# A change to a kernel

A Trainium2 kernel in raw Bass for eight cores. Each change is traced through the code before it is run; then its result is given, and at the end why.

## The inputs

From the reference program:

~~~python
D_MODEL = 2048
BATCH = 1
SEQ = 256
DEPTH = 1
GRID_W = 64
CTX_LEN = 256
CHUNK = 64
EPS = 1e-6
A_HEADS = 16
A_DK = 128
A_DV = 128
A_KW = A_HEADS * A_DK
A_VW = A_HEADS * A_DV
B_HEADS = 4
B_DK = 256
B_DV = 512
B_KW = B_HEADS * B_DK
B_VW = B_HEADS * B_DV
B_RANK = 16
GATE_NORMALIZER = 16.0
IN_COLS = (A_KW, A_VW, A_KW, A_KW, A_VW, B_KW, B_KW, B_VW, B_RANK, B_RANK, B_VW, D_MODEL, D_MODEL)
N_IN = sum(IN_COLS)
kernel_name = 'hgrn2_gla_parallel_prefix_dit_block'
_drawn_inputs = setup_inputs
def setup_inputs(seed: int = 0) -> dict:
    key = jax.random.key(seed)
    ks = jax.random.split(key, 20)
    f32 = jnp.float32
    nrm = lambda k, shape, s: jax.random.normal(k, shape, f32) * s
    return {
        'x': nrm(ks[0], (BATCH, SEQ, D_MODEL), 1.0),
        'c': nrm(ks[1], (BATCH, D_MODEL), 1.0),
        'ctx': nrm(ks[2], (BATCH, CTX_LEN, D_MODEL), 1.0),
        'c_ctx': nrm(ks[3], (D_MODEL,), 1.0),
        'w_ada': nrm(ks[4], (DEPTH, D_MODEL, 3 * D_MODEL), 0.5 * D_MODEL ** -0.5),
        'b_ada': nrm(ks[5], (DEPTH, 3 * D_MODEL), 0.01),
        'norm_g': 1.0 + nrm(ks[6], (DEPTH, D_MODEL), 0.1),
        'w_in': nrm(ks[7], (DEPTH, D_MODEL, N_IN), D_MODEL ** -0.5),
        'hgrn_lb_logits': nrm(ks[8], (DEPTH + 1, 2 * A_KW), 0.5),
        'gla_w_gk': nrm(ks[9], (DEPTH, 2, B_RANK, B_KW), B_RANK ** -0.5),
        'gla_b_gk': nrm(ks[10], (DEPTH, 2, B_KW), 0.1),
        'hgrn_onorm_g': 1.0 + nrm(ks[11], (DEPTH, A_VW), 0.1),
        'gla_onorm_g': 1.0 + nrm(ks[12], (DEPTH, B_VW), 0.1),
        'w_pa': nrm(ks[13], (DEPTH, A_VW, D_MODEL), A_VW ** -0.5),
        'w_pb': nrm(ks[14], (DEPTH, B_VW, D_MODEL), B_VW ** -0.5),
        'w_out': nrm(ks[15], (DEPTH, D_MODEL, D_MODEL), D_MODEL ** -0.5),
        'final_norm_g': 1.0 + nrm(ks[16], (D_MODEL,), 0.1),
    }
def setup_inputs(seed=0):
    import zlib
    import numpy as np
    out = dict(_drawn_inputs(seed))
    spreads = {}
    factors = {'ctx': 2.765,
     'c_ctx': 4.201,
     'b_ada': 7.567,
     'gla_w_gk': 3.548,
     'gla_b_gk': 8.0,
     'hgrn_onorm_g': 5.324,
     'gla_onorm_g': 5.276}
    for name, (base, spread) in spreads.items():
        noise = np.random.default_rng([zlib.crc32(name.encode()), seed]).standard_normal(out[name].shape)
        drawn = base * np.exp(spread * noise) if base else spread * noise
        out[name] = __import__('jax').numpy.asarray(drawn.astype(out[name].dtype))
    for name, factor in factors.items():
        out[name] = (out[name] * factor).astype(out[name].dtype)
    return out
~~~

## The kernel

This version passes the check below. Parts that the changes do not touch are left out, as marked.

~~~python
from contextlib import ExitStack
import numpy as np
import concourse.bass as bass
import concourse.mybir as mybir
from concourse.bass_utils import run_bass_kernel_spmd
F32 = mybir.dt.float32
F32R = mybir.dt.float32r
U32 = mybir.dt.uint32
ALU = mybir.AluOpType
ACT = mybir.ActivationFunctionType
CORES = 8
P = 128
D = 2048
KT = D // P
SEQ = 256
CTX = 256
GRID_W = 64
HALF_W = GRID_W // 2
OWN = SEQ // CORES
MID = 128
EITHER = SEQ - OWN - MID
SLOTS = SEQ + CTX
CTX0 = MID + EITHER
OWN0 = CTX0 + CTX
TILES = SLOTS // P
OWN_P = OWN0 % P
SIDE_BY_SIDE = ((slice(0, CTX0), slice(0, CTX0)), (slice(CTX0, SEQ), slice(OWN0, SLOTS)),
                (slice(SEQ, SLOTS), slice(CTX0, OWN0)))
LATENT_TILES = (0, 1, 3)
LATENTS = SEQ // P
A_HEADS = 16
B_HEADS = 4
B_DK = 256
B_TILES = B_HEADS * B_DK // P
HALF = SEQ // 2
RANK = 16
RPARTS = 3
EPS = 1e-6
GATE_NORMALIZER = 16.0
CH = D // 4
UNIT = 2048
A_LEVELS = OWN.bit_length() - 1
B_LEVELS = HALF.bit_length() - 1
RING = 5
LATE_RING = 8
SPARE = 5
SPARE_SLOT = RING + LATE_RING
SUMS = 4
FF_L = SLOTS - MID
NB = B_TILES * HALF
GROUPS = (("mod0", 16), ("mod1", 16), ("bq", 8), ("aq", 16), ("bg", 16), ("gate", 16), ("mb", 16), ("ag", 16),
          ("ma", 16), ("bv", 16), ("pb", 16), ("ai", 16), ("pa", 16), ("out", 16))
M_BANK = dict(zip([name for name, _ in GROUPS], (0, 1, 0, 1, 0, 1, 0, 1, 0, 1, 1, 0, 1, 0)))
M_BEFORE = {name: [M_BANK[n] for n, _ in GROUPS[:i]].count(M_BANK[name]) for i, (name, _) in enumerate(GROUPS)}
M_UNITS = [(name, kt) for name, n in GROUPS for kt in range(n)]
_MA, _PB = M_UNITS.index(("ma", 0)), M_UNITS.index(("pb", 0))
M_UNITS[_MA:_PB] = M_UNITS[_MA:_MA + KT // 2] + M_UNITS[_MA + KT:_PB] + M_UNITS[_MA + KT // 2:_MA + KT]
FIRST_UNIT = {name: M_UNITS.index((name, 0)) for name, _ in GROUPS}
LAST_UNIT = {name: M_UNITS.index((name, n - 1)) for name, n in GROUPS}
M_HEAD = FIRST_UNIT["aq"]
K_STEPS = B_TILES + 2 * A_HEADS
OUT_STEP = 3
LEV_STEP = OUT_STEP + B_TILES
UNPERM_STEP = LEV_STEP + B_LEVELS + 2
G_STEP = UNPERM_STEP + 1
G_PER_STEP = 3
G_STEPS = -(-KT // G_PER_STEP)
def units_in(k):
    return 4 if G_STEP <= k < G_STEP + G_STEPS else 3
STEP_UNITS, _u = [], M_HEAD
for _k in range(K_STEPS):
    STEP_UNITS.append(list(range(_u, _u + units_in(_k))))
    _u += len(STEP_UNITS[-1])
REST_UNITS = list(range(_u, len(M_UNITS)))
LEFT = FIRST_UNIT["ai"] - _u
LEFT_PER_LEVEL = -(-LEFT // (A_LEVELS + 1))
KEY_HALVES = B_TILES // 2
HALVES_AT = [KT + i for i in (4, 7, 10, 12, 14, 16, 18, 19)]
KEYS_COME = [KT + i for i in (1, 7, 11, 16)]
STREAM, USED_UP = [], []
for _i in range(M_HEAD):
    STREAM += [("K", KEYS_COME.index(_i))] if _i in KEYS_COME else []
    STREAM.append(("M", _i))
    USED_UP += [(None, ("K", HALVES_AT.index(_i) // 2))] if _i in HALVES_AT[::2] else []
    USED_UP.append((None, ("M", _i)))
STREAM.append(("K", KEY_HALVES))
for _k in range(K_STEPS):
    if _k < B_TILES and _k % 2:
        STREAM.append(("K", KEY_HALVES + (_k + 1) // 2))
    elif _k > B_TILES:
        STREAM.append(("K", _k))
    if _k < B_TILES and _k % 2 == 0:
        USED_UP.append((None, ("K", KEY_HALVES + _k // 2)))
    elif _k >= B_TILES:
        USED_UP.append((None, ("K", _k)))
    for _u in STEP_UNITS[_k]:
        STREAM.append(("M", _u))
        if _u == STEP_UNITS[-1][1]:
            USED_UP.append((RING, ("L", KT // 4 - 1)))
        USED_UP.append((None, ("M", _u)))
# ... lines 101 to 105 left out
PARTS_EARLY = sum(u < 2 * KT for u in HALVES_AT)
AT = {what: n for n, what in enumerate(STREAM)}
def places():
    def m_units(name):
        return [("M", FIRST_UNIT[name] + i) for i in range(KT)]
    freed = [(slot, None) for slot in range(RING)] + USED_UP
    low = [(RING + i, ("L", 4 * i + 3)) for i in range(LATE_RING // 2)]
    scores = [(SPARE_SLOT + i, ("S", i == SPARE - 1)) for i in range(2, SPARE)]
    left = [(None, ("M", i)) for i in REST_UNITS[:LEFT]]
    freed += low[1:2] + left + scores + low[2:]
    for turn in range(KT + 2):
        if turn < KT and turn % 4 == 3:
            freed.append((RING + LATE_RING // 2 + turn // 4, ("T", turn)))
        if turn >= 2:
            freed.append((None, m_units("ai")[turn - 2]))
    freed += [(None, what) for what in m_units("pa") + m_units("out")]
    found, fills = [], [0] * (SPARE_SLOT + SPARE)
    for n in range(len(STREAM)):
        slot, what = freed[n]
        if slot is None:
            assert AT[what] < n
            slot = found[AT[what]][0]
        found.append((slot, fills[slot], what))
        fills[slot] += 1
    return found
PLACES = places()
def end_step(name):
    return [LAST_UNIT[name] in units for units in STEP_UNITS].index(True)
def splits(k):
    if k <= B_TILES:
        return [B_TILES + 1 + k] if k else []
    return [2 * k, 2 * k + 1] if k < K_STEPS else []
EARLY = 12
EARLY_STEP = B_TILES + 2 * EARLY + 1
BATCHES = ((0, EARLY), (EARLY, A_HEADS))
def side_steps(k):
    todo = []
    if k == 0:
        todo += [("bqT",), ("rankT",)]
    if k == 1:
        todo.append(("rankP",))
    if 2 <= k < B_TILES + 2:
        todo += [("pm", k - 2), ("z", k - 2)]
    if 1 <= k <= B_TILES:
        todo.append(("tp", k - 1))
    if OUT_STEP + 2 <= k <= LEV_STEP and (k - OUT_STEP) % 2 == 0:
        todo.append(("outT", (k - OUT_STEP) // 2 - 1))
    if OUT_STEP <= k < LEV_STEP:
        todo.append(("out", k - OUT_STEP))
    if LEV_STEP <= k <= LEV_STEP + B_LEVELS:
        todo.append(("lev", k - LEV_STEP))
    if k == UNPERM_STEP - 1:
        todo.append(("ownT",))
    if k == UNPERM_STEP:
        todo.append(("unperm",))
    if G_STEP <= k < G_STEP + G_STEPS:
        todo += [("g", i) for i in range(G_PER_STEP * (k - G_STEP), min(KT + 1, G_PER_STEP * (k - G_STEP + 1)))]
    if EARLY_STEP <= k <= EARLY_STEP + A_LEVELS:
        todo.append(("alev", 0, k - EARLY_STEP))
    if k == end_step("aq") + 2:
        todo.append(("aqT",))
    if k == end_step("bv") + 2:
        todo.append(("obT",))
    if k >= B_TILES + 2 and k % 2 == 0:
        todo.append(("score", (k - B_TILES - 2) // 2))
    if k >= B_TILES + 3 and k % 2:
        todo.append(("scT", (k - B_TILES - 3) // 2))
    return todo
LAST_STEPS = [("score", A_HEADS - 1), ("scT", A_HEADS - 1)] + [("alev", 1, i) for i in range(A_LEVELS + 1)] + \
             [("ga", kt) for kt in range(KT + 1)] + [("oaT",), ("yT",), ("fold",)]
ALL_STEPS = [[("modT", 0), ("modT", 1)]] + [side_steps(k) for k in range(K_STEPS)] + [LAST_STEPS]
SHARED = {"pm": slice(0, SEQ), "outT": slice(SEQ, SEQ + P), "out": slice(SEQ + P, SEQ + 2 * P)}
SIGNALS = {[t for t in todo if t[0] in SHARED][-1] for todo in ALL_STEPS if any(t[0] in SHARED for t in todo)}
def bank_uses():
    uses, count = {}, dict.fromkeys("tbgakl", 0)
    def add(key, bank):
        uses[key] = (bank, count[bank])
        count[bank] += 1
    for todo in ALL_STEPS:
        shared = [t for t in todo if t[0] in SHARED]
        for step in todo:
            kind = step[0]
            if kind in SHARED:
                if step == shared[0]:
                    add(step, "t" if step == ("outT", B_HEADS - 1) else "b")
                uses[step] = uses[shared[0]]
                continue
# ... lines 193 to 211 left out
USE = bank_uses()
QUERIES = [("bqT",), ("aqT",)]
def strided(ap, offset, dims):
    return bass.AP(tensor=ap.tensor, offset=ap.offset + offset, ap=[list(ap.ap[0])] + [list(d) for d in dims])
class Carve:
    def __init__(self, tensor):
        self.tensor, self.at = tensor, 0
    def take(self, n, rows=P):
        self.at += n
        assert self.at <= self.tensor.shape[1], (self.at, self.tensor.shape)
        return self.tensor[0:rows, self.at - n:self.at]
def build_program():
    nc = bass.Bass("TRN2", target_bir_lowering=False)
    def dram(name, shape, dt=F32, kind="ExternalInput"):
        return nc.dram_tensor(name, list(shape), dt, kind=kind).ap()
# ... lines 227 to 246 left out
    B_GATE, B_GAIN, A_GAIN, X_OWN, FINAL = range(5)
    with ExitStack() as stack:
        def sb(name, shape, dt=F32, on=stack):
            return on.enter_context(nc.sbuf_tensor(name, list(shape), dt))
        def sem(name):
            return stack.enter_context(nc.semaphore(name))
        banks = [stack.enter_context(nc.psum_tensor(f"bank{i}", [P, CH], F32)) for i in range(8)]
# ... lines 254 to 300 left out
        y_acc, x_own, fin_row = mb_s, bg_s, ag_s
        small = Carve(sb("small", [P, CH + P + (2 + TILES) * B_HEADS * OWN + (A_HEADS + B_TILES) * OWN]))
        m_tmp, fold = small.take(CH), small.take(P)
        sc_own, sc_other = small.take(B_HEADS * OWN), small.take(B_HEADS * OWN)
        ada_cols = small.take(TILES * B_HEADS * OWN)
        sc_b = ada_cols.rearrange("p (t n) -> p t n", t=TILES)
        qA, qB = small.take(A_HEADS * OWN), small.take(B_TILES * OWN)
# ... lines 308 to 388 left out
        def arrived(eng, what):
            slot, before, _ = PLACES[AT[what]]
            eng.wait_ge(raw_here[slot], 16 * (before + 1))
            return raw[slot]
        def bank_free(pe, key):
            bank, before = USE[key]
            if before:
                pe.wait_ge(bank_read[bank], before)
            return ps[bank]
        def bank_filled(eng, key):
            bank, before = USE[key]
            eng.wait_ge(bank_done[bank], before + 1)
            return ps[bank]
        def after_read(eng, key):
            bank, before = USE[key]
            eng.wait_ge(bank_read[bank], before + 1)
        def done_of(key):
            return bank_done[USE[key][0]]
        def read_of(key):
            return bank_read[USE[key][0]]
        def group_filled(eng, name):
            eng.wait_ge(m_used, LAST_UNIT[name] + 1)
            return ps_m[M_BANK[name]]
        def group_read(name):
            return m_read[M_BANK[name]]
        def queries_here(eng, name):
            eng.wait_ge(m_read[M_BANK[name]], M_BEFORE[name] + 1)
        def low_of(eng, t):
            return eng.tensor_tensor(sc_lo[:, t, :], sc_a[:, t, :], sc_hi[t].bitcast(F32), ALU.subtract)
        def ones(n):
            return strided(one_col, 0, [[0, n]])
        def pair_dims(s, n, offset=0):
            return [[s + offset, 2], [2 * s, n], [1, s]]
        SUM_LEVEL, LOW_LEVEL = 2, 4
        block = stack.enter_context(nc.Block())
        @block.sync
        def _(sp):
            for n, (slot, _, content) in enumerate(PLACES):
                if content is not None:
                    was, j = content
                    if was == "M":
# ... lines 430 to 448 left out
        CONSTS, LATE_CONSTS = 4, 6
# ... lines 450 to 454 left out
            def own_hidden(part):
                at = slice(part * KT // 2, (part + 1) * KT // 2)
                pool.wait_ge(h32_done, (part + 1) * KT // 2)
                pool.tensor_copy(h_own[:, at, :], xT[:, at, OWN0:SLOTS]).then_inc(own_done, 1)
# ... lines 459 to 496 left out
        def _(pe):
            def group_unit(u):
                name, kt = M_UNITS[u]
                bank = ps_m[M_BANK[name]]
                if kt == 0:
                    if M_BEFORE[name]:
                        pe.wait_ge(m_read[M_BANK[name]], M_BEFORE[name])
                    if name in ("mod0", "mod1", "gate"):
                        pe.wait_ge(c_act_done, 1)
                    elif name == "bv":
                        for k in (KT - 2, KT - 1):
                            after_read(pe, ("gM", k))
                    elif name in ("pb", "pa", "out"):
                        after_read(pe, ({"pb": "obT", "pa": "oaT", "out": "yT"}[name],))
                    elif name == "bq":
                        pe.wait_ge(own_done, 1)
                    elif name != "ai":
                        pe.wait_ge(own_done, 2)
                elif name == "bq" and kt == KT // 4:
                    pe.wait_ge(own_done, 2)
                w = arrived(pe, ("M", u))
                if name == "ai":
                    after_read(pe, ("gaM", kt))
                    for i in range(4):
                        for j in range(4):
                            head = 4 * j + i
                            mm = pe.matmul(bank[j * OWN:(j + 1) * OWN, i * P:(i + 1) * P],
                                           g_a[kt % SUMS][:, head * OWN:(head + 1) * OWN], w[:, head * P:(head + 1) * P],
                                           start=kt == 0 and i == 0, stop=kt == KT - 1, skip_group_check=True)
                elif name == "bq":
                    for part in range(2):
                        k = 2 * kt + part
                        at = part * (UNIT // 2)
                        for j in range(4):
                            mm = pe.matmul(bank[j * OWN:(j + 1) * OWN, 0:B_DK], h_own[:, k, :],
                                           w[:, at + j * B_DK:at + (j + 1) * B_DK], start=k == 0, stop=k == KT - 1)
                else:
                    for j in range(4):
                        if name in ("mod0", "mod1"):
                            lhs = c32[:, kt, :]
                        elif name == "gate":
                            lhs = strided(cc_act, kt, [[0, OWN]])
                        elif name == "bv":
                            lhs = g_b[:, kt, j * OWN:(j + 1) * OWN]
                        elif name in ("pb", "pa", "out"):
                            at = (kt % 4) * P + (kt // 4) * OWN
                            lhs = o_t[:, at:at + OWN]
                        else:
                            lhs = h_own[:, kt, :]
                        mm = pe.matmul(bank[j * OWN:(j + 1) * OWN, :], lhs, w[:, j * CH:(j + 1) * CH],
                                       start=kt == 0, stop=kt == KT - 1)
                mm.then_inc(m_used, 1)
            def turn_quarters(key, count, n=4):
                pe.wait_ge(tmp_ready, count)
                bank = ps_m[M_BANK[key[0][:2]]] if key in QUERIES else bank_free(pe, key)
                for i in range(n):
                    mm = pe.transpose(bank[:, i * P:(i + 1) * P], m_tmp[:, i * P:(i + 1) * P], ident[:, :])
                mm.then_inc(q_turned if key in QUERIES else done_of(key), 1)
# ... lines 555 to 567 left out
            def hidden_turned(kind, kt):
                key = (kind + "T", kt)
                pe.wait_ge(sum_ready if kind == "g" else tail_sum, kt + 1)
                bank = bank_free(pe, key)
                h_sum = h_sum_b[kt % G_PER_STEP] if kind == "g" else h_sum_a[:, kt, :]
                for t in range(TILES):
                    mm = pe.transpose(bank[:, t * P:(t + 1) * P], h_sum[:, t * P:(t + 1) * P], ident[:, :])
                mm.then_inc(done_of(key), 1)
            def weighted_sum(kind, kt):
                key = (kind + "M", kt)
                after_read(pe, (kind + "T", kt))
                bank = bank_free(pe, key)
                for t in range(TILES):
                    mm = pe.matmul(bank[:, 0:P], hT[kt % 2][:, t * P:(t + 1) * P], sc_b[:, t, :], start=t == 0,
                                   stop=t == TILES - 1)
                mm.then_inc(done_of(key), 1)
            def side(step):
                kind, i = step[0], (step[1] if len(step) > 1 else None)
                if kind in ("bqT", "aqT", "obT", "oaT", "yT"):
# ... lines 587 to 628 left out
                elif kind == "out":
# ... lines 630 to 636 left out
                    if step in SIGNALS:
                        mm.then_inc(done_of(step), 1)
                elif kind in ("outT", "ownT", "scT"):
                    after_read(pe, {"outT": lambda: ("out", 2 * i + 1), "ownT": lambda: ("lev", B_LEVELS),
                                    "scT": lambda: ("score", i)}[kind]())
                    bank = bank_free(pe, step)
                    src = sc_turn if kind == "scT" else own_turn
                    mm = pe.transpose(bank[:, SHARED.get(kind, slice(0, P))], src[:, :], ident[:, :])
                    if step in SIGNALS or kind != "outT":
                        mm.then_inc(done_of(step), 1)
                elif kind == "lev":
# ... lines 648 to 650 left out
                    for d in range(2):
                        for head in range(B_HEADS):
                            m = 2 * head + d
                            mm = pe.matmul(bank[head * OWN:(head + 1) * OWN, 0:P], q[:, m * OWN:(m + 1) * OWN],
# ... lines 655 to 695 left out
            def key_half(n, dst, half, first_slot=0):
                pe.wait_ge(lo_done, n + 1)
                for i in range(KT // 2):
                    kt = half * (KT // 2) + i
                    if n == 0:
                        pe.wait_ge(h_done, kt + 1)
                    hi, lo = w_hi[n % 2][:, i * P:(i + 1) * P], w_lo[n % 2][:, i * P:(i + 1) * P]
                    pe.matmul(dst, hi, h_hi[:, kt, first_slot:SLOTS], start=n < 2 * B_TILES and i == 0 or kt == 0,
                              stop=False)
                    pe.matmul(dst, hi, h_lo[:, kt, first_slot:SLOTS], start=False, stop=False)
                    mm = pe.matmul(dst, lo, h_hi[:, kt, first_slot:SLOTS], start=False,
                                   stop=n < 2 * B_TILES and i == KT // 2 - 1 or kt == KT - 1)
                mm.then_inc(half_used, 1)
            def rank_half(part):
                pe.wait_ge(wr_here, 16)
                pe.wait_ge(h_hi_done, (part + 1) * KT // 2)
                for kt in range(part * KT // 2, (part + 1) * KT // 2):
                    j = kt % 4
                    mm = pe.matmul(ps["a"][j * 2 * RANK:(j + 1) * 2 * RANK, :], wr_raw[:, kt * 2 * RANK:(kt + 1) * 2 * RANK],
                                   xT[:, kt, :], start=kt < 4, stop=kt >= KT - 4)
                mm.then_inc(rank_done, 1)
            XT_AT = 8
            for u in range(HALVES_AT[-1] + 1):
                if u in HALVES_AT:
                    n = HALVES_AT.index(u)
                    if n >= 2:
                        pe.wait_ge(part_done, n - 1)
                    else:
                        pe.wait_ge(xT_read, KT)
                    key_half(n, ps_k[n % 2][:, :], 0)
                    if n == 0:
                        rank_half(0)
                group_unit(u)
                for kt in range(2 * (u - XT_AT), 2 * (u - XT_AT) + 2):
                    if 0 <= kt < KT:
                        if kt == 0:
                            pe.wait_ge(consts, 16 * CONSTS)
                            pe.wait_ge(xn_done, TILES)
                        if kt >= 2:
                            pe.wait_ge(xT_read, kt - 1)
                        for t in range(TILES):
                            mm = pe.transpose(ps_k[kt % 2][:, t * P:(t + 1) * P], xs[:, t, kt * P:(kt + 1) * P],
                                              ident[:, :])
                        mm.then_inc(xT_done, 1)
                if u in (KT, 2 * KT):
                    turn_quarters(("modT", u // KT - 1), u // KT)
            rest = list(range(HALVES_AT[-1] + 1, M_HEAD))
            for u in rest[:2]:
                group_unit(u)
            rank_half(1)
            for u in rest[2:]:
                group_unit(u)
            pe.wait_ge(late_consts, 16 * LATE_CONSTS)
            pe.wait_ge(part_done, B_TILES)
            def decays_of(k):
                for step in side_steps(k):
                    if step[0] == "z":
                        side(step)
            for k in range(K_STEPS):
                bank = ps_k[k % 2]
                first_slot = MID if k >= B_TILES and (k - B_TILES) % 2 == 0 else 0
                dst = bank[:, 0:SLOTS - first_slot]
                if 2 <= k < B_TILES + 2:
                    pe.wait_ge(bk_read, k - 1)
                elif k >= B_TILES + 2:
                    pe.wait_ge(k_read, k - B_TILES - 1)
                if k < B_TILES:
                    key_half(B_TILES + k, dst, 1)
                    for n, u in enumerate(STEP_UNITS[k]):
                        if n == len(STEP_UNITS[k]) - 1:
                            decays_of(k)
                        group_unit(u)
                else:
                    for half in range(2):
                        key_half(2 * k + half, dst, half, first_slot)
                        if half == 0:
                            decays_of(k)
                    for u in STEP_UNITS[k]:
                        group_unit(u)
                for step in side_steps(k):
                    if step[0] != "z":
                        side(step)
            hidden_turned("ga", 0)
            side(("score", A_HEADS - 1))
            side(("scT", A_HEADS - 1))
            for i in range(A_LEVELS + 1):
                if i == 0:
                    pe.wait_ge(k_read, 2 * A_HEADS)
                side(("alev", 1, i))
                for u in REST_UNITS[:LEFT][LEFT_PER_LEVEL * i:LEFT_PER_LEVEL * (i + 1)]:
                    group_unit(u)
                if i == SUM_LEVEL:
                    pe.wait_ge(sc_hi_done, TILES - 1)
                    weighted_parts(0, range(TILES - 1), False)
                    hidden_turned("ga", 1)
            weighted_parts(1, range(TILES - 1), False)
            ai0 = FIRST_UNIT["ai"]
            pe.wait_ge(sc_done, 1)
            pe.wait_ge(sc_low_done, TILES - 1)
            for kt in range(1, KT + 2):
                if 2 <= kt < KT:
                    hidden_turned("ga", kt)
                if kt <= KT:
                    weighted_parts(kt - 1, range(TILES - 1 if kt <= 2 else 0, TILES), True)
                if kt >= 2:
                    group_unit(ai0 + kt - 2)
            side(("oaT",))
            for kt in range(KT):
                group_unit(FIRST_UNIT["pa"] + kt)
            side(("yT",))
            for kt in range(KT):
                group_unit(FIRST_UNIT["out"] + kt)
            side(("fold",))
        @block.scalar
        def _(act):
            act.dma_start(cc, cc_d).then_inc(c_here, 16)
            for t in range(TILES):
                act.dma_start(xs[:, t, :], x_d[t]).then_inc(x_here[t], 16)
            def split_hi(n):
                k, half = divmod(n, 2)
                w = arrived(act, ("K", k))
                if n >= 2:
                    act.wait_ge(half_used, n - 1)
                act.activation(w_hi[half][:, :], w[:, half * (UNIT // 2):(half + 1) * (UNIT // 2)],
                               ACT.Copy).then_inc(hi_done, 1)
            def inverse_root(dst, src, width):
                act.drain()
                act.activation(dst, src, ACT.Ln, bias=eps_col, scale=1.0 / width)
                act.drain()
                act.activation(dst, dst, ACT.Exp, scale=-0.5).then_inc(rstd_done, 1)
# ... lines 826 to 843 left out
            def hidden_hi(kt):
                act.activation(xT[:, kt, CTX0:OWN0], xT[:, kt, CTX0:OWN0], ACT.Identity,
                               scale=mod[:, 1, 1, kt:kt + 1], bias=mod[:, 0, 1, kt:kt + 1])
                act.wait_ge(h32_done, kt + 1)
                act.drain()
                act.activation(h_hi[:, kt, :], xT[:, kt, :], ACT.Copy).then_inc(h_hi_done, 1)
            def keys_part(n):
                act.wait_ge(half_used, n + 1)
                if n == 0:
                    act.wait_ge(rank_done, 1)
                act.activation(k_part[n], ps_k[n % 2][:, :], ACT.Copy).then_inc(part_done, 1)
# ... lines 855 to 895 left out
            def keys_in(k):
                act.drain()
                bank = ps_k[k % 2]
                act.wait_ge(half_used, 2 * k + 2)
                i = k - B_TILES
                n = SLOTS if i % 2 else FF_L
                if i >= 2:
                    act.wait_ge(kk_read, i - 1)
                act.activation(kk[i % 2][:, 0:n], bank[:, 0:n], ACT.Sigmoid, scale=-1.0).then_inc(k_read, 1)
                act.drain().then_inc(sig_ready, 1)
            def turned_quarters(key, dst, heads, per, scale=1.0):
                act.drain()
                act.wait_ge(q_turned, QUERIES.index(key) + 1)
                name = key[0][:2]
                bank = ps_m[M_BANK[name]]
                act.activation(strided(dst, 0, [[OWN, per], [per * OWN, 4], [1, OWN]]),
                               strided(bank[:, :], 0, [[P, per], [OWN, 4], [1, OWN]]), ACT.Copy,
                               scale=scale).then_inc(group_read(name), 1)
# ... lines 914 to 933 left out
            def decays_exp(m, d):
                act.wait_ge(lf_ready, 2 * m + d + 1)
                at = (1 - d) * NB + m * HALF
                act.activation(fOB[:, at:at + HALF], fB[d][:, 0:HALF], ACT.Exp, scale=-1.0 / GATE_NORMALIZER)
                act.activation(fB[d][:, HALF:SEQ], fB[d][:, HALF:SEQ], ACT.Exp, scale=sel[:, 2 + d:3 + d])
                act.activation(fB[d][:, SEQ:SLOTS], fB[d][:, SEQ:SLOTS], ACT.Exp,
                               scale=-1.0 / GATE_NORMALIZER).then_inc(f_ready, 1)
            def side(step):
                act.drain()
                kind, i = step[0], (step[1] if len(step) > 1 else None)
                if kind == "bqT":
                    turned_quarters(step, qB, B_HEADS, 2, float(B_DK) ** -0.5)
                elif kind == "aqT":
                    turned_quarters(step, qA, A_HEADS, 4)
                elif kind in ("obT", "oaT", "yT"):
                    bank = bank_filled(act, step)
                    act.activation(o_t, bank[:, :], ACT.Copy).then_inc(read_of(step), 1)
                elif kind == "rankT":
                    bank = bank_filled(act, step)
                    act.activation(strided(r_tok, 0, [[RPARTS * 2 * RANK, TILES], [2 * RANK, RPARTS], [1, 2 * RANK]]),
                                   strided(bank[:, :], 0, [[2 * RANK, TILES], [0, RPARTS], [1, 2 * RANK]]),
                                   ACT.Copy).then_inc(read_of(step), 1)
                elif kind == "tp":
                    bank = bank_filled(act, step)
                    if i:
                        bank_filled(act, ("pm", i - 1))
                    act.activation(ktok, bank[:, 0:SEQ], ACT.Copy).then_inc(read_of(step), 1)
                elif kind == "z":
                    decays(i)
                    decays_exp(i, 0)
                    decays_exp(i, 1)
                elif kind == "g" and i < KT:
                    hidden("g", i)
                elif kind == "score":
                    bank = bank_filled(act, step)
                    act.activation(sc_turn[:, :], bank[:, 0:P], ACT.Copy).then_inc(read_of(step), 1)
                elif kind == "scT":
                    bank = bank_filled(act, step)
                    act.activation(sc_a[:, :, i * OWN:(i + 1) * OWN],
                                   bank[:, 0:TILES * OWN].rearrange("p (t n) -> p t n", t=TILES),
                                   ACT.Copy).then_inc(read_of(step), 1)
            def hidden(kind, kt):
                act.drain()
                key = (kind + "T", kt)
                bank = bank_filled(act, key)
                if kt >= 2:
                    bank_filled(act, (kind + "M", kt - 2))
                act.activation(hT[kt % 2], bank[:, :], ACT.Copy).then_inc(read_of(key), 1)
# ... lines 982 to 1007 left out
            for k in range(K_STEPS + 1):
# ... lines 1009 to 1012 left out
                if k - 1 in ends:
                    group_out(ends[k - 1])
                for step in (side_steps(k - 1) if k else []):
                    side(step)
            def turned_in(kt):
                bank = bank_filled(act, ("gaT", kt))
                if kt >= 2:
                    bank_filled(act, ("gaM", kt - 2))
                act.activation(w_hi[kt % 2][:, 0:SLOTS], bank[:, :], ACT.Copy).then_inc(turned_hi, 1)
            act.wait_ge(half_used, 2 * K_STEPS)
            turned_in(0)
            side(("score", A_HEADS - 1))
            side(("scT", A_HEADS - 1))
            act.drain()
            for t in range(TILES - 1):
# ... lines 1028 to 1033 left out
            group_out("ai")
            side(("oaT",))
            side(("yT",))
            act.wait_ge(z_ready, 1)
            act.activation(o_t, m_tmp, ACT.Square, accum_out=z_rstd)
# ... lines 1039 to 1042 left out
        def _(dve):
            def split_lo(n):
                k, half = divmod(n, 2)
                slot = PLACES[AT[("K", k)]][0]
                dve.wait_ge(hi_done, n + 1)
                dve.tensor_tensor(w_lo[half][:, :], raw[slot][:, half * (UNIT // 2):(half + 1) * (UNIT // 2)],
                                  w_hi[half][:, :].bitcast(F32), ALU.subtract).then_inc(lo_done, 1)
# ... lines 1050 to 1074 left out
            def h_low(kt):
                dve.wait_ge(h_hi_done, kt + 1)
                dve.tensor_tensor(h_lo[:, kt, :], xT[:, kt, :], h_hi[:, kt, :].bitcast(F32),
                                  ALU.subtract).then_inc(h_done, 1)
            for part in range(2):
# ... lines 1080 to 1096 left out
                for kt in range(k0, k0 + KT // 2):
# ... lines 1098 to 1103 left out
                    n = PARTS_EARLY + (kt - k0) // 2
                    if part and kt % 2 and n + 2 < B_TILES:
                        split_lo(n + 2)
                h_low(k0 + KT // 2 - 1)
# ... lines 1108 to 1123 left out
            def keys_in(k):
                dve.drain()
                dve.wait_ge(half_used, B_TILES + k + 1)
                for to, at in SIDE_BY_SIDE:
                    mm = dve.tensor_tensor(kraw[k % 3][:, to], ps_k[k % 2][:, at], k_part[k][:, at], ALU.add)
                mm.then_inc(bk_read, 1)
            def rank_in():
                dve.drain()
                bank = bank_filled(dve, ("rankP",))
                dve.tensor_copy(rB[:, :], bank[0:RPARTS * 2 * RANK, :])
                dve.drain()
                low = rB[4 * RANK:6 * RANK, :]
                dve.tensor_tensor(low, bank[4 * RANK:6 * RANK, :], low.bitcast(F32),
                                  ALU.subtract).then_inc(read_of(("rankP",)), 1)
            def keys_b(m):
                dve.drain()
                bank = bank_filled(dve, ("pm", m))
                dve.tensor_copy(kOB[:, m * HALF:(m + 1) * HALF], bank[:, 0:HALF])
                last = dve.tensor_copy(k_other, bank[:, HALF:SEQ])
                if ("pm", m) in SIGNALS:
                    last.then_inc(read_of(("pm", m)), 1)
            def outside_b(m, d):
                dve.drain()
                n = 2 * m + d
                dve.wait_ge(f_ready, n + 1)
                if d == 0 and m:
                    bank_filled(dve, ("out", m - 1))
                own = fOB[:, (1 - d) * NB + m * HALF:(1 - d) * NB + (m + 1) * HALF]
# ... lines 1152 to 1180 left out
                    queries_here(dve, "bq")
                dve.tensor_tensor(qe[:, d, :], qe[:, d, :], qB[:, m * OWN:(m + 1) * OWN], ALU.mult)
                last = dve.tensor_tensor(ec, kraw[m % 3][:, SEQ:SLOTS], ec, ALU.mult)
                if d == 1:
                    last.then_inc(ke_ready, 1)
            def scores_out(m):
                dve.drain()
                bank = bank_filled(dve, ("out", m))
                scores = bank[:, SHARED["out"]]
                if m % 2 == 0:
                    last = dve.tensor_copy(own_turn[:, :], scores)
                else:
                    last = dve.tensor_tensor(own_turn[:, :], own_turn[:, :], scores, ALU.add)
                if ("out", m) in SIGNALS:
                    last.then_inc(read_of(("out", m)), 1)
            def scores_turned(head):
                dve.drain()
                bank = bank_filled(dve, ("outT", head))
                at = slice(head * OWN, (head + 1) * OWN)
                scores = bank[:, SHARED["outT"]]
                dve.tensor_copy(sc_other[:, at], scores[:, 0:OWN])
                last = dve.tensor_copy(sc_b[:, 1:4, at], scores[:, OWN:4 * OWN].rearrange("p (t n) -> p t n", t=3))
                if ("outT", head) in SIGNALS:
                    last.then_inc(read_of(("outT", head)), 1)
            def grow(f, tail, T, lv):
                s = 1 << lv
                n = T // (2 * s)
                dve.tensor_tensor(strided(tail, 0, pair_dims(s, n, T)), strided(tail, 0, pair_dims(s, n, T)),
                                  strided(f, T + 2 * s - 1, [[-(T + 2 * s - 1), 2], [2 * s, n], [0, s]]), ALU.mult)
                dve.drain()
                dve.tensor_tensor(strided(f, 0, pair_dims(s, n, T)), strided(f, 0, pair_dims(s, n, T)),
                                  strided(f, s, [[T - 1, 2], [2 * s, n], [0, s]]), ALU.mult)
                dve.drain()
            def level_b(i):
                dve.drain()
                if i == 0:
                    dve.drain()
                    dve.tensor_tensor(k_lev_b, kOB, kOB, ALU.add).then_inc(lev_ready, 1)
                    dve.memset(tail_b, 1.0)
                    return
                lv = i - 1
                s = 1 << lv
                n, n1 = NB // (2 * s), HALF // (2 * s)
                bank_filled(dve, ("lev", i - 1))
                if lv == 0:
                    dve.tensor_copy(k_lev_b, kOB)
                else:
                    dve.tensor_tensor(strided(k_lev_b, 0, pair_dims(s, n)), strided(kOB, 0, pair_dims(s, n)),
                                      strided(tail_b, 0, pair_dims(s, n, NB)), ALU.mult)
                for side_of in range(2):
                    dims = [[HALF, B_TILES], [2 * s, n1], [1, s]]
                    dve.tensor_tensor(strided(q_all, side_of * s, dims), strided(fOB, side_of * (NB + s), dims),
                                      strided(row_sel[:, :], side_of * s, [[0, B_TILES], [2 * s, n1], [1, s]]), ALU.mult)
                dve.drain()
                dve.tensor_tensor(q_lev_b, strided(q_all, 0, [[4, NB // 4]]), strided(q_all, 1, [[4, NB // 4]]), ALU.add)
                dve.drain()
                dve.tensor_tensor(q_lev_b, q_lev_b, qB, ALU.mult).then_inc(lev_ready, 1)
                if lv < B_LEVELS - 1:
                    grow(fOB, tail_b, NB, lv)
            def level_b_in(i):
                dve.drain()
                bank = bank_filled(dve, ("lev", i))
                if i == 0:
                    dve.tensor_copy(own_turn[:, :], bank[:, 0:P]).then_inc(read_of(("lev", i)), 1)
                else:
                    if i == 1:
                        dve.wait_ge(lm_b_here, 16)
                    dve.copy_predicated(own_turn[:, :], lm_b[:, i - 1, :], bank[:, 0:P]).then_inc(read_of(("lev", i)), 1)
            def own_turned():
                dve.drain()
                bank = bank_filled(dve, ("ownT",))
                dve.tensor_copy(sc_own, bank[:, 0:P]).then_inc(read_of(("ownT",)), 1)
            def unpermuted():
                dve.drain()
                bank = bank_filled(dve, ("unperm",))
                dve.tensor_copy(sc_b[:, 0, :], bank[:, 0:P])
                dve.tensor_tensor(sc_b[:, 1, :], sc_b[:, 1, :], bank[:, P:2 * P], ALU.add)
                dve.tensor_tensor(sc_b[:, 3, :], sc_b[:, 3, :], bank[:, 2 * P:3 * P],
                                  ALU.add).then_inc(read_of(("unperm",)), 1)
            def sum_in(kind, kt):
                dve.drain()
                key = (kind + "M", kt)
                bank = bank_filled(dve, key)
                dve.tensor_copy(g_b[:, kt, :], bank[:, 0:P]).then_inc(read_of(key), 1)
            def head_a(i):
                dve.drain()
                head, d = divmod(i, 2)
                at = slice(head * OWN, (head + 1) * OWN)
                n = SLOTS if d else FF_L
                e0 = MID if d else 0
                c0, o0 = e0 + EITHER, n - OWN
                k, f, e = kk[i % 2], fo, ext[d]
                col = oml[:, d * A_HEADS + head:d * A_HEADS + head + 1]
                dve.wait_ge(sig_ready, i + 1)
                dve.scalar_tensor_tensor(k[:, e0:c0], k[:, e0:c0], col, mask_a[:, d * EITHER:(d + 1) * EITHER],
                                         ALU.mult, ALU.mult)
                if d:
                    dve.tensor_scalar(k[:, 0:e0], k[:, 0:e0], col, None, ALU.mult)
                dve.tensor_scalar(k[:, c0:n], k[:, c0:n], col, None, ALU.mult)
                dve.drain()
                dve.tensor_scalar(f[:, 0:n], k[:, 0:n], -1.0, 1.0, ALU.mult, ALU.add)
                dve.tensor_copy(kA[:, d * CH + head * OWN:d * CH + (head + 1) * OWN], k[:, o0:n])
                if head and d == 0:
                    bank_filled(dve, ("score", head - 1))
                dve.drain()
# ... lines 1286 to 1306 left out
            def grow_a(base, size, lv):
                s = 1 << lv
                n = size // (2 * s)
                dve.tensor_tensor(strided(tail_a, base, pair_dims(s, n, CH)), strided(tail_a, base, pair_dims(s, n, CH)),
                                  strided(fA, base + CH + 2 * s - 1, [[-(CH + 2 * s - 1), 2], [2 * s, n], [0, s]]),
                                  ALU.mult)
                dve.drain()
                dve.tensor_tensor(strided(fA, base, pair_dims(s, n, CH)), strided(fA, base, pair_dims(s, n, CH)),
                                  strided(fA, base + s, [[CH - 1, 2], [2 * s, n], [0, s]]), ALU.mult)
                dve.drain()
# ... lines 1317 to 1360 left out
            def hidden_sum(kt):
                if kt >= G_PER_STEP:
                    bank_filled(dve, ("gT", kt - G_PER_STEP))
                dve.tensor_tensor(h_sum_b[kt % G_PER_STEP], h_hi[:, kt, :].bitcast(F32), h_lo[:, kt, :].bitcast(F32),
                                  ALU.add).then_inc(sum_ready, 1)
            def gain_in(gate, rows):
                dve.wait_ge(rows_here[rows], 16)
                dve.drain()
                dve.tensor_tensor(gate, gate, row_b, ALU.mult)
                dve.drain().then_inc(row_used, 1)
# ... lines 1371 to 1424 left out
            for k in range(K_STEPS + 1):
                before = side_steps(k - 1) if k else []
                for n in splits(k):
                    split_lo(n)
                if 0 < k <= B_TILES:
                    keys_in(k - 1)
                for step in before:
# ... lines 1432 to 1434 left out
                    elif kind == "pm":
                        keys_b(i)
                    elif kind == "outT":
                        scores_turned(i)
                    elif kind == "ownT":
# ... lines 1440 to 1448 left out
                    elif kind == "alev":
                        level_a_in(*step[1:])
                        if step[2] < A_LEVELS:
                            level_a(0, step[2] + 1)
                    elif kind == "g" and i:
                        sum_in("g", i - 1)
                if k > B_TILES:
                    head_a(k - 1 - B_TILES)
                for step in before:
                    if step[0] == "z":
                        outside_b(step[1], 0)
                        outside_b(step[1], 1)
                for step in side_steps(k) if k < K_STEPS else []:
                    if step[0] == "g" and step[1] < KT:
                        hidden_sum(step[1])
                if k == LEV_STEP:
                    level_b(0)
                if k == EARLY_STEP:
# ... lines 1467 to 1469 left out
            def low_in(kt):
                bank = bank_filled(dve, ("gaT", kt))
                dve.wait_ge(turned_hi, kt + 1)
                if kt >= 2:
                    bank_filled(dve, ("gaM", kt - 2))
                dve.tensor_tensor(w_lo[kt % 2][:, 0:SLOTS], bank[:, :], w_hi[kt % 2][:, 0:SLOTS].bitcast(F32),
                                  ALU.subtract).then_inc(read_of(("gaT", kt)), 1)
            def weighted_in(kt):
                bank = bank_filled(dve, ("gaM", kt))
                if kt >= SUMS:
                    dve.wait_ge(m_used, FIRST_UNIT["ai"] + kt - SUMS + 1)
                dve.tensor_copy(g_a[kt % SUMS], bank[:, :]).then_inc(read_of(("gaM", kt)), 1)
            level_a(1, 0)
            low_in(0)
            for i in range(A_LEVELS + 1):
                if i < A_LEVELS:
                    level_a(1, i + 1)
                if i == LOW_LEVEL:
                    low_in(1)
                if i >= SUM_LEVEL and i - SUM_LEVEL < TILES - 1:
                    dve.wait_ge(sc_hi_done, i - SUM_LEVEL + 1)
                    low_of(dve, i - SUM_LEVEL).then_inc(sc_low_done, 1)
# ... lines 1492 to 1504 left out
_PROGRAM = {}
def program():
    if "nc" not in _PROGRAM:
        _PROGRAM["nc"] = build_program()
    return _PROGRAM["nc"]
def slots_of(core):
    start = OWN * (core + 1)
    order = [(start + n) % SEQ for n in range(SEQ - OWN)]
    return order, [OWN * core + n for n in range(OWN)]
def core_constants(core):
# ... lines 1515 to 1534 left out
    lm_b = np.stack([(pair_b >= 1 << lv) & (pair_b < 2 << lv) for lv in range(B_LEVELS)], 1).astype(np.uint32)
    side = np.array([half, 1 - half, -half / GATE_NORMALIZER, (half - 1) / GATE_NORMALIZER], np.float32)
    sel = np.ascontiguousarray(np.broadcast_to(side, (P, 4)))
    row_sel = np.ascontiguousarray(np.broadcast_to((j % 4 == row).astype(np.float32), (P, P)))
    return {"perm": perm, "perm_back": back, "mask_either": mask, "level_masks_a": np.ascontiguousarray(lm_a),
            "level_masks_b": np.ascontiguousarray(lm_b), "core_cols": sel, "row_sel": row_sel}
def by_rows(w):
    return w.reshape(KT, P, -1)
def column_tiles(w):
    return np.ascontiguousarray(w.reshape(KT, P, -1, P).transpose(2, 1, 0, 3)).reshape(-1, P, UNIT)
def kernel(x, c, ctx, c_ctx, w_ada, b_ada, norm_g, w_in, hgrn_lb_logits, gla_w_gk, gla_b_gk, hgrn_onorm_g,
# ... lines 1546 to 1548 left out
    b_ada, lb = arr(b_ada)[0], arr(hgrn_lb_logits)
    widths = (("aq", D), ("ai", D), ("aff", D), ("afb", D), ("ag", D), ("bq", B_HEADS * B_DK), ("bk", B_HEADS * B_DK),
              ("bv", D), ("rank", 2 * RANK), ("bg", D), ("ma", D), ("mb", D))
    w, at = {}, 0
# ... lines 1553 to 1563 left out
    def columns(v, n):
        return np.ascontiguousarray(v.reshape(n, P).T)
    def quarters(v):
        return np.ascontiguousarray(np.repeat(v.reshape(4, 1, CH), OWN, axis=1)).reshape(P, CH)
# ... lines 1568 to 1575 left out
    for back in range(2):
# ... lines 1577 to 1579 left out
        for n, (kind, i) in enumerate(STREAM):
            if kind == "M":
                name, kt = M_UNITS[i]
                stream[n] = groups[name][kt]
            elif i < B_TILES:
# ... lines 1585 to 1616 left out
~~~

## The check

Each version is built for the chip and then run in the instruction-level simulator with its race detector on. The run must end, and the outputs must be finite and agree with the reference within bounds. A version can fail by a data race, a semaphore race, a deadlock, NaN or inf, wrong values, a read of memory that it has not written, or a refusal by the build. The simulator fills memory that was never written with NaN and refuses most reads of bytes that still belong to an earlier tile. The race detector takes semaphore waits and drains, with what follows from them, as order. Queue order serves between TensorE's matmuls and transposes, except in the row-tile case below; on another engine it does not order a compute instruction's write after an earlier compute instruction's read, whatever the distance. It also counts as data races, when nothing orders them, two engines on one PSUM bank and 32-partition quadrant, reads included; two matmuls from different row tiles of one tiling mode into one bank and quadrant; and two Pool instructions in which different Q7 cores both read or both write the same 16 partitions, the cores being counted from each operand's start partition. A wait on an engine's compute instruction covers its earlier compute instructions. Most reads of SBUF or PSUM bytes last written under another tensor's name are refused, padding included.

## Change 1, to the kernel above

~~~diff
--- before.py
+++ after.py
@@ -54,12 +54,13 @@
 M_BEFORE = {name: [M_BANK[n] for n, _ in GROUPS[:i]].count(M_BANK[name]) for i, (name, _) in enumerate(GROUPS)}
 M_UNITS = [(name, kt) for name, n in GROUPS for kt in range(n)]
 _MA, _PB = M_UNITS.index(("ma", 0)), M_UNITS.index(("pb", 0))
-M_UNITS[_MA:_PB] = M_UNITS[_MA:_MA + KT // 2] + M_UNITS[_MA + KT:_PB] + M_UNITS[_MA + KT // 2:_MA + KT]
+MA_FIRST = 10
+M_UNITS[_MA:_PB] = M_UNITS[_MA:_MA + MA_FIRST] + M_UNITS[_MA + KT:_PB] + M_UNITS[_MA + MA_FIRST:_MA + KT]
 FIRST_UNIT = {name: M_UNITS.index((name, 0)) for name, _ in GROUPS}
 LAST_UNIT = {name: M_UNITS.index((name, n - 1)) for name, n in GROUPS}
 M_HEAD = FIRST_UNIT["aq"]
 K_STEPS = B_TILES + 2 * A_HEADS
-OUT_STEP = 3
+OUT_STEP = 4
 LEV_STEP = OUT_STEP + B_TILES
 UNPERM_STEP = LEV_STEP + B_LEVELS + 2
 G_STEP = UNPERM_STEP + 1
@@ -140,6 +141,10 @@
 BATCHES = ((0, EARLY), (EARLY, A_HEADS))
 def side_steps(k):
     todo = []
+    if OUT_STEP + 2 <= k <= LEV_STEP and (k - OUT_STEP) % 2 == 0:
+        todo.append(("outT", (k - OUT_STEP) // 2 - 1))
+    if OUT_STEP <= k < LEV_STEP:
+        todo.append(("out", k - OUT_STEP))
     if k == 0:
         todo += [("bqT",), ("rankT",)]
     if k == 1:
@@ -148,10 +153,6 @@
         todo += [("pm", k - 2), ("z", k - 2)]
     if 1 <= k <= B_TILES:
         todo.append(("tp", k - 1))
-    if OUT_STEP + 2 <= k <= LEV_STEP and (k - OUT_STEP) % 2 == 0:
-        todo.append(("outT", (k - OUT_STEP) // 2 - 1))
-    if OUT_STEP <= k < LEV_STEP:
-        todo.append(("out", k - OUT_STEP))
     if LEV_STEP <= k <= LEV_STEP + B_LEVELS:
         todo.append(("lev", k - LEV_STEP))
     if k == UNPERM_STEP - 1:
@@ -751,6 +752,10 @@
                 for step in side_steps(k):
                     if step[0] == "z":
                         side(step)
+            def outside_of(k):
+                for step in side_steps(k):
+                    if step[0] in ("outT", "out"):
+                        side(step)
             for k in range(K_STEPS):
                 bank = ps_k[k % 2]
                 first_slot = MID if k >= B_TILES and (k - B_TILES) % 2 == 0 else 0
@@ -761,6 +766,7 @@
                     pe.wait_ge(k_read, k - B_TILES - 1)
                 if k < B_TILES:
                     key_half(B_TILES + k, dst, 1)
+                    outside_of(k)
                     for n, u in enumerate(STEP_UNITS[k]):
                         if n == len(STEP_UNITS[k]) - 1:
                             decays_of(k)
@@ -769,11 +775,12 @@
                     for half in range(2):
                         key_half(2 * k + half, dst, half, first_slot)
                         if half == 0:
+                            outside_of(k)
                             decays_of(k)
                     for u in STEP_UNITS[k]:
                         group_unit(u)
                 for step in side_steps(k):
-                    if step[0] != "z":
+                    if step[0] not in ("z", "outT", "out"):
                         side(step)
             hidden_turned("ga", 0)
             side(("score", A_HEADS - 1))
~~~

### Trace

1. The hunks in order.
 - `MA_FIRST = 10`: group "ma" now runs 10 units, not 8, before "bv". This moves unit indices and the order of the weight stream.
 - `OUT_STEP` 3 -> 4: `LEV_STEP` 12, `UNPERM_STEP` 21, `G_STEP` 22. The four-unit steps become 22..27.
 - `side_steps`: "outT" and "out" come before "pm". This touches `SIGNALS`, `USE`, bank "b", and bank "t" for ("outT", 3).
 - `outside_of(k)`: PE issues outT and out after the step's first key half.
 - The closing loop of each PE step skips "z", "outT" and "out".

2. The shared bank "b".
 - At k=6 the shared list is outT 0, out 2, pm 4. PE issues them in that order, with z before pm, so the last issued is pm 4, and that is what `SIGNALS` holds for the step.
 - DVE walks `before` in the same order: `scores_turned`, `scores_out`, `keys_b`. The last one increments `read_of(("pm", m))`.
 - At k=10 the list is outT 2, out 6, with the signal on out 6. At k=11 it is out 7 alone. At k=12 it is outT 3 alone, on bank "t".
 - The columns are disjoint (0:256, 256:384, 384:512) and the accumulation groups follow one another. A later `start` clears bits but not data, as the Trainium skill's PSUM page says, so finished results stay. The issuing lines of "pm" and "out" on PE are left out.

3. Does the earlier wait in the middle of a step close a cycle?
 - At k=7, `bank_free` for out 3 needs step 6's use to have been read, in DVE's iteration 7. DVE first runs `split_lo(16)`, which needs K 8.
 - K 8 has stream index 45 + 21 + 3 = 69. `freed[69]` is `USED_UP[64]`, the last M unit of step 5, already run. ACT's split 16 needs `half_used` 15, which key half 14 of step 6 gives.
 - At k=10 DVE runs splits 20 and 21. Split 21 needs `half_used` 20, given by key half 19 in step 9.
 - At k=12 outT 3 needs out 7, read in iteration 12. Split 25 there needs `half_used` 24, given in step 11. These waits are all met.

4. `outside_b(m, 0)` runs in DVE iteration m+3 and waits for ("out", m-1), now issued in PE step m+3.
 - For m=3 this is iteration 6 and out 2, whose use is signalled by pm 4 at the end of step 6.
 - In step 6, out 2 takes the products of `outside_b(2)`, from iteration 5. Key half 14 was split in iteration 5, and `split_lo(15)` and `keys_in(5)` come first in iteration 6. On the printed lines DVE may stand there until PE ends the step.
 - Whether another buffer written before this wait is read by out(m-1) lies in omitted lines of `outside_b` and `decays`; nothing is concluded from it.

5. `own_turn`: `outT(0)` at k=6 waits with `after_read(("out", 1))`, the use of step 5, whose increment sits on `keys_b(3)`, after `scores_out(1)` in DVE's queue. `scores_out(2)` overwrites `own_turn` only after `bank_filled` for step 6's use, which also holds outT 0. This ordering survives.

6. Unit positions. The groups before "aq" take 16 + 16 + 8 = 40 units, so aq starts at 40, bg 56, gate 72, mb 88, ag 104, ma 120.
 - With `MA_FIRST = 10`: ma 0..9 are 120..129, bv 0..15 are 130..145, ma 10..15 are 146..151, and pb starts at 152.
 - Steps 0..21 take three units each, so step 22 starts at 40 + 66 = 106. Six steps of four give 22: 106-109, up to 27: 126-129.
 - After that, 28: 130-132, 29: 133-135, 30: 136-138, 31: 139-141, 32: 142-144, 33: 145-147, 34: 148-150, 35: 151-153.

7. Does bv start too early for `g_b`? Unit 130 waits for the reads of gM 14 and gM 15. The "g" steps end at k=27 (i = 15, 16), and unit 130 belongs to step 28. DVE reads these sums in iteration 28, behind only splits 56 and 57 and the other side steps of 27. The shift from 8 to 10 units fits this end.

8. Does bv end in time for what consumes it? `if k == end_step("bv") + 2: todo.append(("obT",))`.
 - Before: bv occupied 128..143. Step 21 started at 103, steps 21..26 took four each, and 32 held 142-144. So `end_step("bv")` was 32 and obT ran in step 34.
 - After: the last bv unit is 145, in step 33. So `end_step("bv")` is 33 and obT moves to step 35.

9. The first pb unit, 152, sits in step 35 in both versions. In `group_unit`, for kt == 0 and name "pb", PE runs `after_read(pe, ({"pb": "obT", ...}[name],))`.
 - In step 35 PE runs key halves 70 and 71, then `for u in STEP_UNITS[k]: group_unit(u)` with 151, 152, 153, and only then `for step in side_steps(k)`, which holds ("obT",).
 - So PE waits at unit 152 for a read of the obT bank, while the transposes that fill the bank are behind the wait on PE's own queue.

10. Could another increment release that wait?
 - `after_read` needs `bank_read[bank] >= before + 1`, where `before` counts the bank's earlier uses. Each use gives one read increment, so number before + 1 is obT's own.
 - ACT gives it in its "obT" branch after `bank_filled(act, step)`, which needs PE's `done_of` increment. Later uses of the bank are also issued by PE after the wait.
 - The omitted part of `bank_uses` chooses which bank it is, and the cycle holds for any choice. Neither `outside_of` nor `decays_of` issues obT. In the old order, obT in step 34 came before unit 152.

11. The other moves: ma still ends at 151 in step 35, aq at 55 in step 5, ag at 119 in step 25. bv uses M bank 1 and ma bank 0, so interleaving them keeps the accumulations apart. The weight stream is built from `M_UNITS`, so its contents follow.

12. Weighing: PE stops for ever at unit 152 in step 35 on every schedule, waiting for its own later obT. The possible hazards in omitted lines of step 4 are not shown by printed code. The forecast is a deadlock.

Verdict before the run: it deadlocks (chance of passing: 3 in 100).

### Result

The version deadlocked.

~~~text
DeadlockException: Deadlock detected!
simulate(): machine quiescent with 5 timeline(s) still parked — deadlock:
  Core 0: PE waits for ACT, ACT waits for PE.
  Core 0: PE is stuck at I-4104 (EventSemaphore, just before kernel.py:547): bank_read_t (Sem179) is 28 and must be >= 29. ACT I-6296 (Activation, kernel.py:957) would add 1, but comes 1 instruction after I-6295, where ACT is stuck; 18 more instructions would add to it.
  Core 0: ACT is stuck at I-6295 (EventSemaphore, just before kernel.py:957): bank_done_t (Sem173) is 28 and must be >= 29. PE I-4134 (Matmult, kernel.py:554) would add 1, but comes 30 instructions after I-4104, where PE is stuck; 18 more instructions would add to it.
  Core 0: PL is stuck at I-632 (EventSemaphore, just before kernel.py:493): half_used (Sem156) is 72 and must be >= 79. PE I-4163 (Matmult, kernel.py:707) would add 1, but comes 59 instructions after I-4104, where PE is stuck; 7 more instructions would add to it.
  Core 0: DVE is stuck at I-7811 (EventSemaphore, just before kernel.py:1364): bank_done_b (Sem174) is 31 and must be >= 32. PE I-4128 (Matmult, kernel.py:690) would add 1, but comes 24 instructions after I-4104, where PE is stuck; 11 more instructions would add to it.
  Core 0: SP is stuck at I-431 (EventSemaphore, just before kernel.py:444): m_used (Sem151) is 152 and must be >= 153. PE I-4109 (Matmult, kernel.py:547) would add 1, but comes 5 instructions after I-4104, where PE is stuck; 63 more instructions would add to it.
~~~

## Trying a fix

Steps 8 to 10 of the trace found this fault. PE stands at the pb unit 152 of step 35, where `bank_read_t` must reach 29. ACT would give that count after obT, whose `bank_done_t` 29 lies 30 instructions further down PE's queue. A repair has to put the obT transposes before that unit.

~~~diff
--- before.py
+++ after.py
@@ -778,8 +778,10 @@
                             outside_of(k)
                             decays_of(k)
+                    if ("obT",) in side_steps(k):
+                        side(("obT",))
                     for u in STEP_UNITS[k]:
                         group_unit(u)
                 for step in side_steps(k):
-                    if step[0] not in ("z", "outT", "out"):
+                    if step[0] not in ("z", "outT", "out", "obT"):
                         side(step)
             hidden_turned("ga", 0)
~~~

PE fills bank t before units 151 to 153, and ACT already reached its obT copy, so unit 152 is released. Bank t was free at count 28, and scT still follows, so its use order holds; alev likely uses bank b. `m_tmp` is turned before unit 151, so the wait for "ma" covers that read. The risks are a `tmp_ready` supplied later than expected on left-out lines, and races from `OUT_STEP` that the deadlock hid. Chance of passing: 72 in 100.

The patched version passed the check.

The run confirms that obT ahead of unit 152 frees PE, and no race shows behind the deadlock; the patched version was not run on a chip. The patch cures the fault and keeps both constants, but units 151 to 153 now queue behind obT. `end_step("bv") + 1` would be another place, untested. The forecast's bank for alev, use order of bank t and cover for `m_tmp` rest on left-out lines.

## Why change 1 failed

The deciding rule comes from `group_unit` and the loop over steps: a wait on PE's queue cannot depend on a matmul that PE issues later. Before the change, the distance between the end of bv and the first pb unit kept obT one step ahead of its wait, though no printed line states that distance as a condition. Of the two constants, `MA_FIRST = 10` alone takes that lead away: bv's last unit becomes 145, which falls in step 33 with `OUT_STEP` 3 or 4.

A chip would hang too: PE cannot pass a wait whose count depends on its own later matmul.

The trace in hindsight. Steps 8 to 10 decided it, and they hold. The message also names the bank, t, which step 10 rightly left open. The doubt in step 4, about buffers in left-out lines, and the PE lines that step 2 left open did not decide the result. The patched version keeps `OUT_STEP = 4` and the new order of "out" and "outT" and passes, so the check finds no fault in them.

To carry over. When units of one group are moved in an interleaved schedule, recompute the step where each dependent side step falls, and compare it with the step of the first unit that waits for its result, following the order in which the queue issues units and side steps within a step.
